# A change to a kernel

A Trainium2 kernel in raw Bass. Each change is traced through the code before it is run; then its result is given, and at the end why.

## The inputs

From the reference program:

~~~python
D_MODEL = 1024
BATCH = 1
SEQ = 256
DEPTH = 1
POOL_WIDTH = D_MODEL // 2
POOL_WINDOWS = (2, 4, 8, 16)
POOL_GROUPS = len(POOL_WINDOWS)
POOL_GROUP_DIM = POOL_WIDTH // POOL_GROUPS
HEAD_DIM = 64
ATTN_WIDTH = D_MODEL - POOL_WIDTH
ATTN_HEADS = ATTN_WIDTH // HEAD_DIM
MIX_WIDTH = POOL_WIDTH + ATTN_WIDTH
MOBA_BLOCK = 256
MOBA_TOPK = 3
Q_CHUNK = 128
ROPE_THETA = 10000.0
MEM_LEN = 256
XATTN_HEADS = 4
XATTN_HEAD_DIM = D_MODEL // XATTN_HEADS
D_FF = 2816
CONV_WIDTH = 3
EPS = 1e-6
GRID_W = 64
CTX_LEN = 256
N_HEADS = 6
QK_NOPE_DIM = 128
QK_ROPE_DIM = 64
V_HEAD_DIM = 128
Q_LORA_RANK = 384
KV_LORA_RANK = 256
MLA_WIDTH = N_HEADS * V_HEAD_DIM
FOURIER_GROUPS = 4
FOURIER_GROUP_DIM = 64
FOURIER_WIDTH = FOURIER_GROUPS * FOURIER_GROUP_DIM
MIX_WIDTH_2 = MLA_WIDTH + FOURIER_WIDTH
IN_PROJ_WIDTH = FOURIER_WIDTH + Q_LORA_RANK + KV_LORA_RANK + QK_ROPE_DIM
ROPE_BASE = 10000.0
Q_BLOCK = 128
N_EXPERTS = 32
TOP_K = 4
D_FF_2 = 1024
SWIGLU_LIMIT = 7.0
RMS_EPS = 1e-6
def setup_inputs(seed=0):
    out = dict(first_inputs(seed))
    for name, value in second_inputs(seed + 1).items():
        if name != "x":
            out[name + "_2"] = value
    return out
def setup_inputs(seed=0):
    import zlib
    import numpy as np
    out = dict(_drawn_inputs(seed))
    spreads = {}
    factors = {'q_norm_g': 2.785,
     'norm_xattn_g': 3.32,
     'xq_norm_g': 3.2,
     'conv_b': 4.195,
     'b_mod_2': 2.775,
     'norm_attn_pre_2': 3.139,
     'norm_attn_post_2': 3.244,
     'norm_ffn_post_2': 5.172,
     'norm_q_lat_2': 7.01,
     'norm_kv_lat_2': 5.187,
     'b_router_2': 3.148,
     'b_gate_2': 8.0,
     'b_up_2': 8.0,
     'b_down_2': 8.0}
    for name, (base, spread) in spreads.items():
        noise = np.random.default_rng([zlib.crc32(name.encode()), seed]).standard_normal(out[name].shape)
        drawn = base * np.exp(spread * noise) if base else spread * noise
        out[name] = __import__('jax').numpy.asarray(drawn.astype(out[name].dtype))
    for name, factor in factors.items():
        out[name] = (out[name] * factor).astype(out[name].dtype)
    return out
~~~

## The kernel

This version passes the check below. Parts that the changes do not touch are left out, as marked.

~~~python
import concourse.bass as bass
import numpy as np
from concourse import mybir
from contextlib import ExitStack
D, T, P = 1024, 256, 128
DC = D // P
RING = 12
TILES = 16
HEADS, HEAD = 8, 64
XHEADS, XHEAD = 4, 256
FF = 2816
FF_CHUNKS = FF // P
# ... lines 13 to 135 left out
GAIN_N = PARAM["mix_g"][1]
assert PARAM["mix_g"][0] == 0
def build_program(nc, input_in, mem_in, ctx_in, front_w, gate_w, up_w, down_w, table_in,
# ... lines 139 to 141 left out
    ACT, ALU, AX = mybir.ActivationFunctionType, mybir.AluOpType, mybir.AxisListType
    MUL, ADD, SUB = ALU.mult, ALU.add, ALU.subtract
    stack = ExitStack()
    with stack:
# ... lines 146 to 152 left out
        X = first[:, GAIN_N:GAIN_N + DC * T].rearrange("p (c t) -> p c t", c=DC)
        par = first[:, DC * T:]
        H = sb("normed", [P, DC, T])
# ... lines 156 to 169 left out
        stats = sb("stats", [P, 96])
# ... lines 171 to 215 left out
        XTOK = X[:, :, :].rearrange("p (t a) n -> p t (a n)", t=2)
# ... lines 217 to 274 left out
        bank = [stack.enter_context(nc.psum_tensor(f"bank{i}", [P, 512], F32)) for i in range(8)]
# ... lines 276 to 285 left out
        cross_bank = bank[4:8]
# ... lines 287 to 314 left out
        s_wide_h = sem("wide_normed_ready")
# ... lines 316 to 319 left out
        s_dve = sem("dve_step")
# ... lines 321 to 338 left out
        s_ff_sums = sem("ff_sums_done")
# ... lines 340 to 408 left out
        def normed_chunk(eng, stage, c):
            eng.wait_ge(s_wide_h, WIDE_NORMED.index(stage) * DC + c + 1)
# ... lines 411 to 691 left out
        def _(pe):
# ... lines 693 to 785 left out
            for w in "qk":
                for j in range(2):
                    project(f"{w}{j}", (FIRST_CHUNK[w] + j) * TILES, DC, h_of,
                            ready=(lambda k: normed_chunk(pe, "x", k)) if (w, j) == ("q", 0) else None)
# ... lines 790 to 885 left out
            for j in range(4):
                if j:
                    quartered(f"xq{j}")
                else:
                    project("xq0", FIRST_CHUNK["xq"] * TILES, DC, h_of, ready=lambda k: normed_chunk(pe, "xn", k))
# ... lines 891 to 899 left out
            def cross_scores(h):
                normed_stage(pe, "kx1")
                read(pe, f"xq{h}")
                for t in range(2):
                    for c in range(2):
                        mm = pe.matmul(cross_bank[h][:, t * T:(t + 1) * T],
# ... lines 906 to 1016 left out
            ff_up_matmuls(1, ff_up(1, slot, here, True), lambda k: normed_chunk(pe, "f", k))
# ... lines 1018 to 1129 left out
            def residual_rows(j):
                t, half = divmod(j, 2)
                o = begin(f"xt{j}")
                for c in range(4):
                    mm = pe.transpose(o[:, c * P:(c + 1) * P], X[:, 4 * half + c, t * P:(t + 1) * P], ident)
# ... lines 1135 to 1159 left out
            residual_rows(2)
            residual_rows(3)
            latent_attend(LHEADS - 1)
            read(pe, "fw")
            def mix_product(o, of, w, ks=range(4)):
                for k in ks:
                    mm = pe.matmul(o[:, :], of[:, k, :], w(k), start=(k == 0), stop=(k == 3))
                return mm
            def mix_tile(k_half, half):
                return lambda k: tile((FIRST_CHUNK["w2o"] + 2 * half + k_half) * TILES + 4 * k, 4)
            def mix_sum(w):
                return lambda k: w[:, k * 512:(k + 1) * 512]
            def mix_sums_here(n):
                pe.wait_ge(s_quarter, QUARTER_SUMS["mix_w"] + n)
            def turn_rows(t):
                for half in range(2):
                    pe.wait_ge(s_xnew, 2 * t + half + 1)
                    o = begin(f"yt{2 * t + half}")
                    for c in range(4):
                        at = (4 * half + c) * P
                        mm = pe.transpose(o[:, c * P:(c + 1) * P], XTOK[:, t, at:at + P], ident)
                    end(mm)
            def router_product(t):
                pe.wait_ge(s_rg, 1)
                for c in range(DC):
                    if c % 4 == 0:
                        read(pe, f"yt{2 * t + c // 4}")
                    q = c % 4
                    mm = pe.matmul(logits_of[t][32 * q:32 * (q + 1), :], router_g[:, c, :],
                                   YT[t][:, c * P:(c + 1) * P], start=(c < 4), stop=(c >= 4))
                mm.then_inc(s_lg, 1)
            def turn_logits(t):
                pe.wait_ge(s_lge, t + 1)
                pe.matmul(turned_of[t], logits_e[:, t * P:(t + 1) * P], const("fold"),
                          start=True, stop=True).then_inc(s_lt, 1)
            for k in range(4):
                read(pe, f"ao{k}")
            end(mix_product(begin("w2o0"), mix_of(0, 0), mix_tile(0, 0)))
            pe.wait_ge(s_in["wr"], 32)
            for c in range(DC):
                q = c % 4
                mm = pe.matmul(shift_at[32 * q:32 * (q + 1), :], router_w[:, c, :], mod[:, 3 * DC + c, :],
                               start=(c < 4), stop=(c >= 4))
            mm.then_inc(s_shift, 1)
            for k in range(4, LHEADS):
                read(pe, f"ao{k}")
            end(mix_product(begin("w2o1"), mix_of(1, 0), mix_tile(1, 0)))
            mix_sums_here(1)
            end(mix_product(begin("w2o2"), mix_s[0], mix_sum(mix_t1)))
            mix_sums_here(2)
            end(mix_product(begin("w2o3"), mix_s[1], mix_tile(0, 0)))
            pe.wait_ge(s_shift_w, 1)
            pe.matmul(shift_row_at, shift_wide, const("fold"), start=True, stop=True).then_inc(s_shift, 1)
            end(mix_product(begin("w2o4"), mix_s[3], mix_tile(1, 1)))
            mix_sums_here(3)
            end(mix_product(begin("w2o5"), mix_s[2], mix_tile(0, 1)))
            turn_rows(0)
            mix_sums_here(4)
            o = begin("w2o6")
            last = mix_of(1, 1), mix_sum(mix_t4)
            mix_product(o, *last, range(0, 2))
            router_product(0)
            mix_product(o, *last, range(2, 3))
            turn_logits(0)
            end(mix_product(o, *last, range(3, 4)))
            def gather_half(t, half):
                to = (bank_down, bank_turn)[half]
                for c in range(4):
                    at = (4 * half + c) * P
                    mm = pe.matmul(to[:, c * P:(c + 1) * P], XTOK[:, t, at:at + P], PICK[:, t, :],
                                   start=(t == 0 and c == 0), stop=(t == 1), skip_group_check=True)
                return mm
            keep_warm(8, slot_bank("gt"))
            turn_rows(1)
            pe.wait_ge(s_choice, 1)
            pe.matmul(rank_of_half[0], const("before"), picked[:, 0, :], start=True,
                      stop=True).then_inc(s_rk, 1)
            keep_warm(2, slot_bank("gt"))
            router_product(1)
            keep_warm(1, slot_bank("gt"))
# ... lines 1240 to 1252 stand in the diff
                for t in range(2):
                    for q in range(4):
                        mm = pe.matmul(o[32 * q:32 * (q + 1), t * P:(t + 1) * P], gates[:, t, :], ident,
                                       start=True, stop=True)
                end(mm)
            def sum_base():
                for name in ("w2o6", "yt2", "yt3", "gt"):
                    read(pe, name)
                pe.wait_ge(s_in["moe_tables"], 16)
                for part in range(2):
                    if part:
                        pe.wait_ge(s_base, 4)
                    for t in range(2):
                        for half in range(2):
                            q = 2 * half + part
                            of = slice(32 * q, 32 * (q + 1))
                            mm = pe.matmul(total[2 * t + half][:, part * T:(part + 1) * T],
                                           gates_t[of, t * P:(t + 1) * P], b_down[of, :],
                                           start=(part == 0), stop=True, skip_group_check=True)
                            if part == 0:
                                mm.then_inc(s_base, 1)
            def gather(g, bank_read):
                pe.wait_ge(s_picked, g + 1)
                for half, to in enumerate((bank_down, bank_gate)):
                    if half == 1:
                        bank_read()
                    for c in range(4):
                        for t in range(2):
                            at = (4 * half + c) * P
                            mm = pe.matmul(to[:, c * P:(c + 1) * P], XTOK[:, t, at:at + P],
                                           PICK[:, t, :], start=(t == 0), stop=(t == 1))
                    mm.then_inc(s_gath, 1)
            def in_ring(r, moved=None):
                slot = (r + FIRST_SLOT) % RING
                here = 16 * (r // RING + 1)
                if moved is None and r in (RING, RING + 2):
                    pe.wait_ge(refill_here[(r - RING) // 2], 16)
                elif moved is None and r in SINGLY:
                    pe.wait_ge(expert_here[slot + 1], 16)
                else:
                    pe.wait_ge(expert_here[slot - slot % 2], here if moved is None else moved + here)
                return ring[:, slot, :]
            def expert_product(to, tokens, chunks, first, turns):
                for c in chunks:
                    at = first + c
                    if turns is None and at in SINGLES:
                        pe.wait_ge(single_here[SINGLES.index(at)], 16)
                        weights = single_slab[SINGLES.index(at)]
                    elif turns is None and at in STASHED:
                        pe.wait_ge(stash_here[at - STASHED.start], 16)
                        weights = stash[at - STASHED.start]
                    elif turns is None and at in LATE:
                        pe.wait_ge(late_here[at - LATE.start], 16)
                        weights = late_slab[at - LATE.start]
                    elif turns is None:
                        weights = in_ring(ring_turn(at))
                    else:
                        weights = in_ring(at, turns * 16)
                    for i in range(2):
                        k = 2 * c + i
                        for half in range(2):
                            mm = pe.matmul(to[half * SLOTS:(half + 1) * SLOTS, :], tokens(k),
                                           weights[:, half * D + i * HALF:half * D + (i + 1) * HALF],
                                           start=(k == 0), stop=(k == DC - 1))
                    mm.then_inc(s_chunk, 1)
            def member(m):
                return lambda k: XS[:, k, m * SLOTS:(m + 1) * SLOTS]
            def activated(b):
                def operand(k):
                    at = (2 * (k % 4) + k // 4) * SLOTS
                    return expert_act[b][:, at:at + SLOTS]
                return operand
            def turn_blocks(of, done):
                for j in range(4):
                    mm = pe.transpose(bank_turn[:, j * P:(j + 1) * P], of[:, j * P:(j + 1) * P], ident)
                mm.then_inc(done, 1)
            def turn_weights():
                for t in range(2):
                    mm = pe.transpose(bank_gate[:, t * P:(t + 1) * P], PICKG[:, t, :], ident)
                mm.then_inc(s_gt, 1)
# ... lines 1333 to 1405 left out
            for half in range(2):
                gather_half(1, half).then_inc(s_gath, 1)
# ... lines 1408 to 1544 left out
        def _(act):
            n_act, n_sq = [0], [0]
            def step(ins):
                ins.then_inc(s_act, 1)
                n_act[0] += 1
                act.wait_ge(s_act, n_act[0])
# ... lines 1551 to 1554 left out
            def wide_squares(pair_ready, of=lambda j: X[:, 2 * j:2 * j + 2, :], to=SQ):
# ... lines 1556 to 1558 left out
            def gained_squares(ready, to, gain, done):
                for j in range(4):
                    ready(j)
                    for c in (2 * j, 2 * j + 1):
                        act.activation(to[:, c, :], X[:, c, :], ACT.Copy, scale=param(gain, c)).then_inc(done, 1)
                    act.activation(SQ[:, 2 * j:2 * j + 2, :], X[:, 2 * j:2 * j + 2, :], ACT.Square)\
# ... lines 1565 to 1578 left out
            def load_table(function):
                act.activation(stats[:, 80:81], eps[:, 0:1], function)
# ... lines 1581 to 1625 left out
            def exps(ranges, unit, at, in_, scale):
                act.wait_ge(s_max, unit + 1)
                for i, (a, b) in enumerate(ranges):
                    ins = act.activation(PR[:, at, a:b], in_[:, a:b], ACT.Exp,
                                         bias=stats[:, 2 * (unit % 8) + i:2 * (unit % 8) + i + 1],
                                         scale=scale,
                                         accum_out=stats[:, 32 + 2 * (unit % 8) + i:
# ... lines 1633 to 1667 left out
            def cross_exps(h):
                unit = HEADS + h
                act.wait_ge(s_max, unit + 1)
                for t in range(2):
                    at = 2 * (unit % 8) + t
                    ins = act.activation(PR[:, h, t * T:(t + 1) * T], cross_bank[h][:, t * T:(t + 1) * T],
                                         ACT.Exp, bias=stats[:, at:at + 1],
                                         scale=q_scale[:, 2 * h + t:2 * h + t + 1],
                                         accum_out=stats[:, 32 + at:33 + at])
# ... lines 1677 to 1823 left out
            def row_squares(of, at, half):
                return act.activation(junk[half], of, ACT.Square,
                                      accum_out=stats[:, at + half:at + half + 1])
# ... lines 1827 to 1829 left out
            def mean_base(at, base):
                step(act.activation(stats[:, base:base + 1], stats[:, at:at + 1], ACT.Identity,
                                    bias=eps[:, 0:1], scale=1.0 / D))
            def mean_root(at, base, to, done):
                act.activation(stats[:, to:to + 1], stats[:, at:at + 1], ACT.Sqrt,
                               bias=stats[:, base:base + 1], scale=1.0 / D).then_inc(done, 1)
# ... lines 1836 to 1868 left out
            for t in range(2):
                act.activation(top_x[:, t, 0:4], top_v[:, t, 0:4], ACT.Exp, bias=stats[:, 64 + t:65 + t],
                               scale=1.0, accum_out=stats[:, 66 + t:67 + t]).then_inc(s_gate_v, 1)
# ... lines 1872 to 1931 left out
            def out_squares(t, half):
                act.activation(up_n, total[2 * t + half][:, :], ACT.Square,
                               accum_out=stats[:, 70 + 2 * t + half:71 + 2 * t + half]).then_inc(s_out_sq, 1)
# ... lines 1935 to 1944 left out
        def _(dve):
            n_dve, n_h, n_soft, n_rot = [0], [0], [0], [0]
            def step(ins, to=s_dve, n=n_dve):
                ins.then_inc(to, 1)
                n[0] += 1
                dve.wait_ge(to, n[0])
# ... lines 1951 to 1957 left out
            def norm_residual(gain, rstd):
                for c in range(DC):
                    dve.scalar_tensor_tensor(out=H[:, c, :], in0=X[:, c, :], scalar=param(gain, c),
# ... lines 1961 to 2012 left out
            for j in range(4):
                dve.wait_ge(s_in[f"x{j // 2}"], 16)
                for c in (2 * j, 2 * j + 1):
                    dve.tensor_scalar(KX[:, c, :], X[:, c, :], param("mix_g", c), None, MUL)\
# ... lines 2017 to 2094 left out
            def normalise(ranges, unit, at):
                s = stats[:, 32 + 2 * (unit % 8):34 + 2 * (unit % 8)]
# ... lines 2097 to 2103 left out
            def causal_max(h):
# ... lines 2105 to 2109 left out
                dve.tensor_reduce(stats[:, 2 * h:2 * h + 1], p[:, 0:P], AX.X, ALU.max, negate=True)
                step(dve.tensor_reduce(stats[:, 2 * h + 1:2 * h + 2], p[:, P:3 * P], AX.X, ALU.max,
                                       negate=True), s_max, n_max)
# ... lines 2113 to 2134 left out
                dve.tensor_tensor(t2, b11, t1, SUB).then_inc(s_quarter, 1)
                dve.wait_ge(s_quarter, QUARTER_SUMS[name] + 3)
                dve.tensor_tensor(t4, b10, t2, SUB).then_inc(s_quarter, 1)
            def quarter_inputs(stage, ready):
                s1, s2, s3, s4 = quarter_a[stage]
                a = lambda k_half, t: quarter_of(stage, k_half, t)
                ready()
                dve.tensor_tensor(s1, a(0, 1), a(1, 1), ADD).then_inc(s_quarter, 1)
                dve.tensor_tensor(s3, a(0, 0), a(0, 1), SUB).then_inc(s_quarter, 1)
                dve.wait_ge(s_quarter, QUARTER_SUMS[stage] + 1)
                dve.tensor_tensor(s2, s1, a(0, 0), SUB).then_inc(s_quarter, 1)
                dve.wait_ge(s_quarter, QUARTER_SUMS[stage] + 3)
                dve.tensor_tensor(s4, a(1, 0), s2, SUB).then_inc(s_quarter, 1)
            def two(ap):
                return ap.rearrange("p (c n) -> p c n", c=2)
            def quarters_added(name):
                j, work = int(name[2]), quarter_work[name[:2]]
                x = wide(X, 2 * j)
                one, six, both = work[:, 0:P], work[:, P:2 * P], work[:, 2 * P:4 * P]
                o = slot_bank(name + "a")
                full(dve, name + "a")
                step(dve.tensor_copy(one, o[:, 0:P]), s_merge, n_merge)
                dve.tensor_tensor(x[:, 0:P], o[:, 0:P], x[:, 0:P], ADD)
                step(dve.tensor_tensor(six, o[:, P:2 * P], one, ADD), s_merge, n_merge)
                dve.tensor_tensor(two(both), two(o[:, 2 * P:4 * P]), over(six, 2), ADD)
                evac(dve, dve.tensor_tensor(x[:, 3 * P:4 * P], o[:, 3 * P:4 * P], x[:, 3 * P:4 * P], ADD), name + "a")
                dve.tensor_tensor(x[:, P:3 * P], both, x[:, P:3 * P], ADD)
                step(dve.tensor_tensor(x[:, 3 * P:4 * P], both[:, 0:P], x[:, 3 * P:4 * P], ADD), s_merge, n_merge)
                full(dve, name)
                evac(dve, dve.tensor_tensor(x[:, 0:3 * P], slot_bank(name)[:, 0:3 * P], x[:, 0:3 * P], ADD), name)
            def quarters_out(name, of):
                six, o = quarter_work[quarter_stage(name)][:, 0:P], slot_bank(name + "a")
                full(dve, name + "a")
                step(dve.tensor_copy(of[:, 0:P], o[:, 0:P]), s_merge, n_merge)
                step(dve.tensor_tensor(six, o[:, P:2 * P], of[:, 0:P], ADD), s_merge, n_merge)
                step(dve.tensor_tensor(two(of[:, P:3 * P]), two(o[:, 2 * P:4 * P]), over(six, 2), ADD), s_merge, n_merge)
                evac(dve, dve.tensor_tensor(of[:, 3 * P:4 * P], o[:, 3 * P:4 * P], of[:, P:2 * P], ADD), name + "a")
                full(dve, name)
                evac(dve, dve.tensor_tensor(of[:, 0:3 * P], slot_bank(name)[:, 0:3 * P], of[:, 0:3 * P], ADD), name)
            def added(name):
                j = int(name[2])
                full(dve, name)
                evac(dve, dve.tensor_tensor(X[:, 2 * j:2 * j + 2, :], pair(slot_bank(name)),
                                            X[:, 2 * j:2 * j + 2, :], ADD), name)
            quarter_weights("wo1")
            quarter_inputs("wo", lambda: [read(dve, f"o{j}") for j in range(4)])
            quarter_weights("wo2")
            added("wo0")
            quarter_weights("wo3")
            quarters_added("wo1")
            quarters_added("wo2")
            add_squares("xn", 1)
            add_squares("xn", 2)
            quarters_added("wo3")
            quarter_weights("xq1")
            add_squares("xn", 3)
            quarter_inputs("xq", lambda: normed_chunk(dve, "xn", DC - 1))
            full(dve, "xn_sum")
            evac(dve, dve.tensor_scalar(x_mean[:, :], slot_bank("xn_sum")[:, 0:2], EPS / D, EPS * EPS,
                                        MUL, ADD), "xn_sum")
            quarter_weights("xq2")
            quarters_out("xq1", wide(QK, 2))
            quarter_weights("xq3")
            def query_mean(j):
                name = f"xqs{j}"
                full(dve, name)
                evac(dve, dve.scalar_tensor_tensor(
                    out=pair(q_scale[:, 4 * j:4 * j + 4]), in0=pair(slot_bank(name)[:, 0:4]),
                    scalar=1.0 / XHEAD, in1=over(x_mean[:, :], 2), op0=MUL, op1=ADD), name)
            def query_scale(j):
                dve.wait_ge(s_q_root, j + 1)
                step(dve.reciprocal(q_scale[:, 4 * j:4 * j + 4], q_scale[:, 4 * j:4 * j + 4]))
            squared(dve, "xq1")
            add_heads(0)
            quarters_out("xq2", wide(QK, 4))
            query_mean(0)
            query_scale(0)
            quarters_out("xq3", wide(QK, 6))
            squared(dve, "xq3")
            add_heads(1)
# ... lines 2215 to 2224 stand in the diff
                normalise(((0, T), (T, 2 * T)), HEADS + h, h)
            cross_max(0)
            query_mean(1)
            query_scale(1)
            cross_max(1)
            cross_normalise(0)
            cross_max(2)
            cross_normalise(1)
            cross_max(3)
            cross_normalise(2)
            cross_normalise(3)
            quarter_weights("xo1")
            quarter_weights("xo2")
            def ff_weight_sums(f):
                i = SEVEN.index(f)
                w, slot, here = ff_ring(f)
                t1, t2, t4 = ff_b[i % 2]
                dve.wait_ge(chunk_here[slot], here)
                if i >= 2:
                    dve.wait_ge(s_ff_up, SEVEN[i - 2] + 1)
                b00, b10, b01, b11 = [weight_part(w, k_half, half) for half in range(2) for k_half in range(2)]
                dve.tensor_tensor(t1, b01, b00, SUB).then_inc(s_ff_sums, 1)
                dve.wait_ge(s_ff_sums, WEIGHT_SUMS[f] + 1)
                dve.tensor_tensor(b01, b11, b01, SUB).then_inc(s_ff_sums, 1)
                dve.tensor_tensor(t2, b11, t1, SUB).then_inc(s_ff_sums, 1)
                dve.wait_ge(s_ff_sums, WEIGHT_SUMS[f] + 3)
                dve.tensor_tensor(t4, b10, t2, SUB).then_inc(s_ff_sums, 1)
            quarter_inputs("xo", lambda: [read(dve, f"co{h}") for h in range(4)])
            take_mod(0)
            squared(dve, "ctx")
            halve(KX, "ctx")
            added("xo0")
            quarter_weights("xo3")
            quarters_added("xo1")
            ff_weight_sums(2)
            add_squares("f", 1)
            quarters_added("xo2")
            add_squares("f", 2)
            quarters_added("xo3")
            add_squares("f", 3)
            def norm_context(j):
                if j == 0:
                    read(dve, "ctx_sum")
                    dve.wait_ge(s_in["ctx"], 16)
                    step(dve.reciprocal(ctx_rstd[:, :], ctx_rstd[:, :]))
                    for c in range(DC):
                        ins = dve.scalar_tensor_tensor(out=CT[:, c, :], in0=CT[:, c, :],
                                                       scalar=gains[:, 1, c:c + 1], in1=ctx_rstd[:, :],
                                                       op0=MUL, op1=MUL)
                    step(ins)
                elif j == 1:
                    for c in range(DC):
                        ins = dve.tensor_scalar(CT[:, c, :], CT[:, c, :], mod[:, c, 1:2], None, ADD)
                    normed(ins)
            dve.wait_ge(s_f_root, 1)
            step(dve.reciprocal(SQ[:, 0, :], SQ[:, 0, :]))
            norm_residual("ffn_g", SQ[:, 0, :])
            dve.wait_ge(s_ff_up, 1)
            dve.tensor_tensor(first_up, pair(ff_bank[0][:, :]), over(SQ[:, 0, :], 2), MUL).then_inc(s_ff_first, 1)
            def ff_taps(f, b):
                dve.wait_ge(s_ff_base, f + 1)
                for half in range(2):
                    ps, to = ff_source(f, half), ff_conv[half][b]
                    for back, taps in ((1, "conv_w1"), (2, "conv_w0")):
                        w = par[:, bass.ds(PARAM[taps][0] + half * FF_CHUNKS + f, 1)]
                        ins = dve.scalar_tensor_tensor(out=to[:, back:T], in0=ps[:, 0:T - back],
                                                       scalar=w, in1=to[:, back:T], op0=MUL, op1=ADD)
                        if half == 1 and back == 2:
                            ins.then_inc(s_ff_conv, 1)
                        else:
                            ins.then_inc(s_ff_tap, 1)
                            dve.wait_ge(s_ff_tap, f * 3 + 2 * half + back)
            def ff_gate(f, b):
                dve.wait_ge(s_ff_silu, f + 1)
                dve.wait_ge(s_ff_conv, f + 1)
                dve.tensor_tensor(ff_act[b], ff_conv[0][b], ff_conv[1][b], MUL).then_inc(s_ff_act, 1)
            def ff_input_sums():
                s1, s2, s3, s4 = ff_a
                dve.tensor_tensor(s1, token_half(0, 1), token_half(1, 1), ADD).then_inc(s_ff_sums, 1)
                dve.tensor_tensor(s3, token_half(0, 0), token_half(0, 1), SUB).then_inc(s_ff_sums, 1)
                dve.wait_ge(s_ff_sums, INPUT_SUMS + 1)
                dve.tensor_tensor(s2, s1, token_half(0, 0), SUB).then_inc(s_ff_sums, 1)
                dve.wait_ge(s_ff_sums, INPUT_SUMS + 3)
                dve.tensor_tensor(s4, token_half(1, 0), s2, SUB).then_inc(s_ff_sums, 1)
            def ff_merge(f):
                i = SEVEN.index(f)
                one, six, seventh, fifth = [ff_read[i % 2][:, j * P:(j + 1) * P] for j in range(4)]
                dve.wait_ge(s_ff_read, 3 * i + 2)
                dve.tensor_tensor(six, six, one, ADD).then_inc(s_ff_sums, 1)
                dve.wait_ge(s_ff_sums, MERGES[f] + 1)
                dve.tensor_tensor(seventh, seventh, six, ADD).then_inc(s_ff_sums, 1)
                dve.wait_ge(s_ff_sums, MERGES[f] + 2)
                dve.tensor_tensor(ff_u[i % 2][:, 3 * P:4 * P], fifth, seventh, ADD).then_inc(s_ff_sums, 1)
                dve.wait_ge(s_ff_up, f + 1)
                dve.tensor_tensor(ff_u[i % 2][:, P:3 * P].rearrange("p (c n) -> p c n", c=2),
                                  ff_bank[2 * ((f + 1) % 2) + 1][:, P:3 * P].rearrange("p (c n) -> p c n", c=2),
# ... lines 2321 to 2328 stand in the diff
            for f in range(1, FF_CHUNKS):
                if f == FF_CHUNKS - 1:
                    ff_merge(f)
                    ff_taps(f - 1, (f - 1) % 4)
                    ff_taps(f, f % 4)
                else:
                    if f - 1 in SEVEN:
                        ff_taps(f - 1, (f - 1) % 4)
                    if f in SEVEN:
                        ff_merge(f)
                    else:
                        ff_taps(f, f % 4)
                if f > 4:
                    dve.wait_ge(s_ff_down, (f - 1) // 2 - 1)
                ff_gate(f - 1, (f - 1) % 4)
                if f > 1 and f + 2 in SEVEN:
                    ff_weight_sums(f + 2)
                if f == 5:
                    norm_context(0)
                elif f == 9:
                    norm_context(1)
                for n in MODULATED_AT.get(f, ()):
                    modulate(n // DC, n % DC)
            dve.wait_ge(s_ff_down, (FF_CHUNKS - 1) // 2 - 1)
            ff_gate(FF_CHUNKS - 1, (FF_CHUNKS - 1) % 4)
            for n in MODULATED_AT[FF_CHUNKS]:
                modulate(n // DC, n % DC)
            dve.wait_ge(s_ff_down, FF_CHUNKS // 2)
            for j in range(4):
                dve.tensor_tensor(X[:, 2 * j:2 * j + 2, :], pair(ff_total[j]),
                                  X[:, 2 * j:2 * j + 2, :], ADD).then_inc(s_res, 1)
            def times_rstd(name, rs):
                read(dve, name)
                step(dve.reciprocal(rs, rs))
                for j in range(4):
                    dve.tensor_tensor(H[:, 2 * j:2 * j + 2, :], X[:, 2 * j:2 * j + 2, :], over(rs, 2),
                                      MUL).then_inc(s_rs, 1)
            for j in range(1, 4):
                add_squares("n", j)
            dve.wait_ge(s_res, 4)
            times_rstd("n_sum", MIX[:, 0, :])
            take_mod(1)
            fold(2, "apost", 2, 0, False, s_gains)
            take_mod(2)
            fold(3, "fpre", 4, 0, True)
            fold(4, "fpost", 5, 0, False, s_gains)
            quarter_weights("xrq")
            quarter_inputs("in2", lambda: modulated_chunk(dve, "n", DC - 1))
            quarter_weights("xql")
            squared(dve, "kv")
            dve.tensor_tensor(SQ[:, 0:2, :], SQ[:, 0:2, :], SQ[:, 2:4, :], ADD).then_inc(s_sum, 1)
            quarters_out("xrq", first_latents)
            quarter_weights("xfo")
            read(dve, "kvs")
            rs = SQ[:, 0:2, :]
            step(dve.reciprocal(rs, rs))
            for c in range(2):
                for t in range(2):
                    kv = KVL[:, c, t * T:(t + 1) * T]
                    ins = dve.scalar_tensor_tensor(out=kv, in0=kv, scalar=param("kvlat_g", c),
                                                   in1=SQ[:, t, :], op0=MUL, op1=MUL)
            normed(ins)
            quarters_out("xql", wide(QL, 1))
            quarters_out("xfo", wide(UF, 0))
            dve.wait_ge(s_in["dft"], 48)
            rotate(KX[:, 2:3, :], KX[:, 7:8, :], cos2, sin2, 1)
            read(dve, "qls")
            step(dve.reciprocal(SQ[:, 4, :], SQ[:, 4, :]))
            scale_all(QL, QL, lambda c: param("qlat_g", c), SQ[:, 4, :], 3)
            rotate(QR[:, 0:2, :], SQ[:, 5:7, :], cos2, sin2, 2)
            rotate(QR[:, 2:3, :], SQ[:, 7:8, :], cos2, sin2, 1)
            def latent_max(h, t):
                for i in range(2):
                    unit = latent_unit(h, t, i)
                    at = 2 * ((HEADS + XHEADS + unit) % 8)
                    dve.wait_ge(s_scored, unit + 1)
                    step(dve.tensor_reduce(stats[:, at:at + 1], score_bank[t][i][:, :], AX.X, ALU.max,
                                           negate=True))
                    step(dve.tensor_scalar(stats[:, at:at + 1], stats[:, at:at + 1],
                                           (NOPE + ROPE) ** -0.5, None, MUL), s_max, n_max)
# ... lines 2409 to 2468 left out
            def rstd(at, root_done, t):
                dve.wait_ge(root_done, t + 1)
                return dve.reciprocal(stats[:, at:at + 1], stats[:, at:at + 1])
            def new_rows(t):
                step(rstd(74 + t, s_mix_root, t))
                for half in range(2):
                    at = slice(half * HALF, (half + 1) * HALF)
                    dve.scalar_tensor_tensor(out=XTOK[:, t, at], in0=XTOK[:, t, at],
                                             scalar=stats[:, 74 + t:75 + t], in1=RTOK[:, t, at],
# ... lines 2478 to 2487 left out
            def top_logits(t):
                dve.wait_ge(s_lt, t + 1)
                step(dve.scalar_tensor_tensor(out=logits[:, t, :], in0=turned_of[t],
                                              scalar=stats[:, 82 + t:83 + t], in1=shift_row,
# ... lines 2492 to 2498 left out
            def sum_choice(t):
                step(dve.tensor_reduce(picked[:, t, :], choice[:, t, :, :].rearrange("p k e -> p e k"),
                                       AX.X, ADD), s_choice, n_choice)
# ... lines 2502 to 2506 left out
            def pick_half(t, ranks):
                for m, rank_of in enumerate(ranks):
                    ins = dve.tensor_scalar(PICK[:, t, m * SLOTS:(m + 1) * SLOTS], iota[:, 0:SLOTS],
                                            rank_of(t), stats[:, 82 + t:83 + t], ALU.is_equal, MUL)
# ... lines 2511 to 2569 left out
            for t in range(2):
                ins = dve.tensor_scalar(stats[:, 64 + t:65 + t], top_v[:, t, 0:1], -1.0, None, MUL)
# ... lines 2572 to 2611 left out
            def pick_wide(e):
                for t in range(2):
                    ins = dve.tensor_scalar(PICK[:, t, :], const("slots"), rank[:, t, bass.ds(e, 1)],
                                            stats[:, 82 + t:83 + t], ALU.is_equal, MUL)
# ... lines 2616 to 2644 left out
            for t in range(2):
                dve.wait_ge(s_gate_v, t + 1)
                step(dve.reciprocal(stats[:, 68 + t:69 + t], stats[:, 66 + t:67 + t]))
                step(dve.tensor_tensor(choice[:, t, :, :], choice[:, t, :, :],
                                       bcast(top_x[:, t, 0:TOPK], E), MUL))
                step(dve.tensor_reduce(gates[:, t, :], choice[:, t, :, :].rearrange("p k e -> p e k"),
                                       AX.X, ADD))
                ins = dve.tensor_scalar(gates[:, t, :], gates[:, t, :], stats[:, 68 + t:69 + t], None, MUL)
# ... lines 2653 to 2681 left out
            step(dve.tensor_reduce(extra_f, table_e, AX.X, ADD))
            step(dve.tensor_copy(extra_e[:, :], extra_f))
            step(dve.tensor_tensor(table_e, table_e, over(blocks_e, 16), MUL))
            step(dve.tensor_reduce(extra_base, table_e, AX.X, ADD))
# ... lines 2686 to 2735 left out
            def mean_base(t):
                dve.wait_ge(s_out_sq, t + 1)
                dve.tensor_scalar(stats[:, 84 + t:85 + t], stats[:, 70 + 2 * t:71 + 2 * t], 1.0 / D, EPS,
                                  MUL, ADD).then_inc(s_out_base, 1)
            def final(t):
                step(rstd(74 + t, s_root, t))
                for half in range(2):
                    at = slice(half * HALF, (half + 1) * HALF)
                    dve.scalar_tensor_tensor(out=UTOK[:, t, at], in0=UTOK[:, t, at],
                                             scalar=stats[:, 74 + t:75 + t], in1=XTOK[:, t, at],
# ... lines 2746 to 2758 left out
        at, n = TABLE[name]
# ... lines 2760 to 2842 left out
        at, n = PARAM[name]
# ... lines 2844 to 2861 left out
        at = 64 * (g % 2)
# ... lines 2863 to 2893 left out
~~~

## The check

Each version is built for the chip and then run in the instruction-level simulator with its race detector on. The run must end, and the outputs must be finite and agree with the reference within bounds. A version can fail by a data race, a semaphore race, a deadlock, NaN or inf, wrong values, a read of memory that it has not written, or a refusal by the build. The simulator fills memory that was never written with NaN and refuses most reads of bytes that still belong to an earlier tile.

## Change 1, to the kernel above

~~~diff
--- before.py
+++ after.py
@@ -1240,13 +1240,13 @@
             turn_logits(1)
             pe.wait_ge(s_pick0, 1)
             gather_half(0, 0)
+            gather_half(0, 1)
             pe.wait_ge(s_choice, 2)
             pe.matmul(rank_of_half[1], ones[:, :], picked[:, 0, :], start=True, stop=False)
             pe.matmul(rank_of_half[1], const("before"), picked[:, 1, :], start=False,
                       stop=True).then_inc(s_rk, 1)
             pe.matmul(counts_at, ones[:, :], picked[:, 0, :], start=True, stop=False)
             pe.matmul(counts_at, ones[:, :], picked[:, 1, :], start=False, stop=True).then_inc(s_rk, 1)
-            gather_half(0, 1)
             def turn_gates():
                 pe.wait_ge(s_router, 2)
                 o = begin("gt")
@@ -2215,10 +2215,9 @@
             def cross_max(h):
                 at = 2 * ((HEADS + h) % 8)
                 dve.wait_ge(s_cross_scored, h + 1)
-                for i in range(2):
-                    step(dve.tensor_reduce(stats[:, at + i:at + i + 1], cross_bank[h][:, i * T:(i + 1) * T],
-                                           AX.X, ALU.max, negate=True))
                 s = stats[:, at:at + 2]
+                step(dve.tensor_reduce(s, cross_bank[h][:, :].rearrange("p (t n) -> p t n", t=2),
+                                       AX.X, ALU.max, negate=True))
                 step(dve.tensor_tensor(s, s, q_scale[:, 2 * h:2 * h + 2], MUL), s_max, n_max)
             def cross_normalise(h):
                 dve.wait_ge(s_exp, HEADS + h + 1)
@@ -2321,8 +2320,8 @@
                                   over(six, 2), ADD).then_inc(s_ff_sums, 1)
                 dve.wait_ge(s_ff_sums, MERGES[f] + 4)
                 dve.wait_ge(s_ff_read, 3 * i + 3)
+            ff_input_sums()
             ff_taps(0, 0)
-            ff_input_sums()
             ff_weight_sums(3)
             fold(0, "apre", 1, 0, True)
             fold(1, "apre", 1, 1, True)
~~~

### Trace

1. Inventory.
   - Hunk 1 (PE): `gather_half(0, 1)` moves above `pe.wait_ge(s_choice, 2)`. It writes `bank_turn` from `XTOK[:, 0, ...]` and `PICK[:, 0, :]`. Nearby are `rank_of_half[1]`, `counts_at` and `s_rk`.
   - Hunk 2 (DVE): in `cross_max`, two `tensor_reduce` calls of [P,256] become one of [P,2,256] into `stats[:, at:at + 2]`. There is one `s_dve` step fewer per head.
   - Hunk 3 (DVE): `ff_input_sums()` moves from after `ff_taps(0, 0)` to before it. It touches `ff_a`, `token_half(...)` and `s_ff_sums`.

2. Hunk 1, operands. Is `PICK[:, 0, :]` complete for the second half? `pe.wait_ge(s_pick0, 1)` stands before `gather_half(0, 0)`, which reads the same `PICK[:, 0, :]` over all columns. `XTOK[:, 0, ...]` columns 512..1023 were already read by `turn_rows(0)` after waiting for `s_xnew` 2. Both operands are covered.

3. Hunk 1, bank. The first matmul has `start=(t == 0 and c == 0)`, so it clears the bits of `bank_turn`, and `gather_half(1, 1)` later adds without start. If `rank_of_half[1]`, `counts_at` or `turned_of[1]` lay in `bank_turn`, the new order could clear bits or collide with DVE's read in `top_logits(1)`. The layout lines are left out, so this stays open and carries no finding. The number of `s_rk` increments is unchanged.

4. Hunk 2, shapes. For h=0, `at = 2 * (8 % 8)` = 0; for h=2 it is 4; for h=3 it is 6. The input view `p (t n) -> p t n` with t=2 is [128,2,256], 2 KiB per partition, exactly one bank. AX.X leaves [128,2], matching `s`. One PSUM input and an fp32 SBUF output are legal for VectorE. Values equal those of the two reductions, `negate` included.

5. Hunk 2, ordering. The wait `s_cross_scored >= h + 1` preceded both old reads, and it precedes the single new one. The following in-place multiply by `q_scale` reads `s` after `step`, whose wait is on the incremented `n_dve`. That counter is built at trace time, so the lost step shifts later values consistently. No printed line of another engine waits on `s_dve`. This hunk closes.

6. Hunk 3, counts. Do the `s_ff_sums` constants still hold? `ff_taps` uses `s_ff_base`, `s_ff_tap` and `s_ff_conv` only. The order on `s_ff_sums` stays `ff_weight_sums(2)`, input sums, `ff_weight_sums(3)`. Thus `INPUT_SUMS + 1` and `+ 3` mean the same increments. `ff_input_sums` waits only for its own increments, so it adds no deadlock.

7. Hunk 3, the source data. The sequence is now: `norm_residual("ffn_g", SQ[:, 0, :])`, which writes H[:, 0..7, :] on DVE; `dve.wait_ge(s_ff_up, 1)`; `first_up` multiply with `then_inc(s_ff_first, 1)`; then `s1 = token_half(0, 1) + token_half(1, 1)`. `token_half` is defined in omitted lines, but these sums are the quarter inputs of the normed up-projection, hence H in chunks 0-3 and 4-7. What proves that H chunk 7 has landed before s1 reads it?

8. Candidate: `s_ff_up >= 1`. Chunk 0's product is multiplied afterwards by `over(SQ[:, 0, :], 2)`, the reciprocal root. It was therefore formed on operands not yet normalised, and does not need `norm_residual`. Only chunk 1 is printed with `normed_chunk(pe, "f", k)`. So this wait can be met before the H writes finish.

9. Candidate: a wait inside `norm_residual`. Its tail is omitted; the printed head shows a bare per-chunk write, and PE consumes such chunks through `s_wide_h`. No printed wait follows on DVE. Elsewhere DVE names its readiness explicitly, as in `quarter_inputs("xq", lambda: normed_chunk(dve, "xn", DC - 1))`; `ff_input_sums` has no such argument.

10. What the old order supplied: `ff_taps(0, 0)` began with `dve.wait_ge(s_ff_base, 1)`, and then waited on `s_ff_tap` 1, 2, 3, which DVE's own later taps increment. A completed tap lies after the H writes on the FIFO, so the writes were done before the sums. Now those waits come after the reads.

11. Does queue order close it? The Trainium skill's VectorE page says the DRAIN does not make a same-engine read-after-write safe and that a semaphore is needed. One intervening op removed the effect in measurement, and `first_up` stands between. That helps values on silicon, yet it is no completion wait, and the race detector looks for ordering.

12. Remaining place: `ff_taps(0, 0)` placed later only delays `ff_conv` for chunk 0; `ff_gate(0, 0)` still waits for `s_ff_conv` 1. No cycle appears.

13. Weighing: hunk 2 is clean, and hunk 1 depends on an unseen bank layout. Hunk 3 removes the only printed waits between DVE's H writes and DVE's reads of H, on every schedule. The forecast is a data race on the normed activations; what could overturn it is an unseen wait at the end of `norm_residual`.

Verdict before the run: it fails with a data race (chance of passing: 22 in 100).

### Result

The version failed with a data race.

~~~text
RaceCondition: Single-core race (core 0)
READ(normed) without proper synchronization with prior op WRITE(normed) which is DVE instruction #312, but this READ is only synchronized with DVE instructions through #311.
Prior Instruction I-7860 : DVE TensorScalarPtr wait:S[dve_step]>=58 out=[dt.float32@normed_set:[[2048, 128], [1, 256]]] in=[dt.float32@residual_set+8:[[2376, 128], [1, 256]], dt.float32@residual_set+2072:[[2376, 128], [1, 1]], dt.float32@squares_set:[[2048, 128], [1, 256]]] op0=AluOpType.mult reverse0=False op1=AluOpType.mult reverse1=False apply_transpose=False is_tensor_scalar_addr=False is_scalar_tensor_tensor=True is_tensor_tensor_scan=False negate_second_output=False  update:S[wide_normed_ready]++1
Current Instruction I-7870 : DVE TensorTensor out=[dt.float32@cross_values_slab_set:[[2048, 128], [1, 512]]] in=[dt.float32@normed_set+128:[[2048, 128], [256, 4], [1, 128]], dt.float32@normed_set+1152:[[2048, 128], [256, 4], [1, 128]]] op=AluOpType.add  update:S[ff_sums_done]++1
~~~

## Trying a fix

Steps 7 and 13 found it: DVE #312, I-7860, writes `normed` chunk 0 and increments `wide_normed_ready`; I-7870, `s1`'s add, reads at +128 and +1152, ordered only through #311. The sums need a wait for all eight chunks, as `quarter_inputs("xq", ...)` gets.

~~~diff
--- before.py
+++ after.py
@@ -2299,4 +2299,5 @@
                 dve.tensor_tensor(ff_act[b], ff_conv[0][b], ff_conv[1][b], MUL).then_inc(s_ff_act, 1)
             def ff_input_sums():
+                normed_chunk(dve, "f", DC - 1)
                 s1, s2, s3, s4 = ff_a
                 dve.tensor_tensor(s1, token_half(0, 1), token_half(1, 1), ADD).then_inc(s_ff_sums, 1)
~~~

`normed_chunk(dve, "f", DC - 1)` waits for the eighth increment of stage "f", so the chunk writes complete before `s1` and `s3` read `H`. Those increments likely all come from earlier DVE writes, as the message shows for chunk 0, so no cycle arises and no `s_ff_sums` count moves. The remaining risk is hunk 1, whose bank layout is left out and which the first race may have hidden. Chance of passing: 83 in 100.

The patched version passed the check.

The run confirms that the wait closes the race; it was not run on a chip. The patch cures the fault and adds no more order than `s1` needs, since that sum reads all eight chunks. It keeps all three hunks and gives up only a start of the sums before the `H` writes land. The wait could equally stand just before the call `ff_input_sums()`. Hunks 1 and 2 were not tested alone. The forecast called its source of the increments only likely; for chunks 1 to 7 it rests on the left-out tail of `norm_residual`.

## Why change 1 failed

The rule, from the message and the Trainium skill's VectorE page, is that program order on the DVE does not order a write before a later read; a semaphore wait does. Before the change, the `s_ff_tap` waits inside `ff_taps(0, 0)` covered the `H` writes.

On a chip, stale data is unlikely: the skill page measured that one intervening DVE op removes the effect, and `first_up` intervenes. That is a measurement, not a guarantee, and this kernel was not run there.

The trace in hindsight. The forecast was right, by the right cause. Steps 7, 8 and 10 decided it, and they hold. Step 7 asked about chunk 7; the message names chunk 0, the first of the same eight unordered writes. Steps 7, 8 and 9 leaned on left-out lines: `token_half`, chunk 0's product and the tail of `norm_residual`. The result settles what the forecast needed of all three: the read is of `normed`, and neither the wait on `s_ff_up` nor any wait in `norm_residual` covers the writes. Step 9's "No printed wait follows on DVE" and step 13's "the only printed waits" are too wide: `dve.wait_ge(s_ff_up, 1)` still stands between the `H` writes and the sums, but it does not cover those writes. Step 3's doubt about the bank of `bank_turn` is settled for the checker, since the patched version keeps that hunk and passes.

To carry over. When a block moves up past another on the same engine's queue, list the semaphore waits inside the block it passes and check whether they were the only completion proof for data that the moved block reads or overwrites.
